# Filling the second half of the stacked attention keys by a Pool-queue DMA instead of a ScalarE copy, with the matching semaphore counts

A Trainium2 kernel in raw Bass, reviewed for correctness before it was run.

## The reference

~~~python
import math
import jax, jax.numpy as jnp
from jax import lax
import numpy as np
D_MODEL = 1024
BATCH = 1
SEQ = 512
DEPTH = 2
CHUNK = 64
N_EVEN = (DEPTH + 1) // 2
N_ODD = DEPTH // 2
RMS_EPS = 1e-6
ROPE_THETA = 10000.0
DN_HEADS = 4
DN_DK = 128
DN_DV = 128
DN_CONV = 4
DN_QK = DN_HEADS * DN_DK
DN_V = DN_HEADS * DN_DV
DIFF_HEADS = 4
DIFF_HD = 64
DIFF_QK = DIFF_HEADS * 2 * DIFF_HD
DIFF_V = DIFF_HEADS * 2 * DIFF_HD
Q_BLOCK = 128
IN0_SPLITS = (3 * DN_QK if DN_QK == DN_V else 2 * DN_QK + DN_V, DN_HEADS, DN_HEADS, DN_V, DIFF_QK, DIFF_QK, DIFF_V)
IN0_WIDTH = sum(IN0_SPLITS)
MIX0_OUT = DN_V + DIFF_V
CA_HEADS = 16
CA_HD = D_MODEL // CA_HEADS
CA_LEFT_CHUNKS = 8
REL_CLIP = 256
D_FF = 2816
FFN_CONV = 3
kernel_name = "hybrid_deltanet_diffattn_chunkband_convffn"
def rmsnorm(x, g):
    xf = x.astype(jnp.float32)
    y = xf * lax.rsqrt(jnp.mean(xf * xf, axis=-1, keepdims=True) + RMS_EPS)
    return (y * g.astype(jnp.float32)).astype(x.dtype)
def l2norm(x):
    return x * lax.rsqrt(jnp.sum(x * x, axis=-1, keepdims=True) + RMS_EPS)
def split_cols(t, sizes):
    return jnp.split(t, [int(v) for v in np.cumsum(sizes)[:-1]], axis=-1)
def causal_dwconv(x, w):
    K, C = w.shape
    return lax.conv_general_dilated(
        x, w[:, None, :].astype(x.dtype), window_strides=(1,), padding=[(K - 1, 0)],
        dimension_numbers=("NWC", "WIO", "NWC"), feature_group_count=C)
def rope_tables(S, dim):
    inv = 1.0 / (ROPE_THETA ** (jnp.arange(0, dim, 2, dtype=jnp.float32) / dim))
    ang = jnp.arange(S, dtype=jnp.float32)[:, None] * inv[None, :]
    return jnp.cos(ang), jnp.sin(ang)
def apply_rope(x, cos, sin):
    half = x.shape[-1] // 2
    x1 = x[..., :half].astype(jnp.float32)
    x2 = x[..., half:].astype(jnp.float32)
    return jnp.concatenate([x1 * cos - x2 * sin, x2 * cos + x1 * sin], axis=-1).astype(x.dtype)
def gated_deltanet(q, k, v, a, b, A_log, dt_bias):
    out_dtype = v.dtype
    Bsz, S, H, dk = q.shape
    dv = v.shape[-1]
    n = S // CHUNK
    q = l2norm(q.astype(jnp.float32)) * (dk ** -0.5)
    k = l2norm(k.astype(jnp.float32))
    v = v.astype(jnp.float32)
    beta = jax.nn.sigmoid(b.astype(jnp.float32))
    g = -jnp.exp(A_log.astype(jnp.float32)) * jax.nn.softplus(a.astype(jnp.float32) + dt_bias.astype(jnp.float32))
    def chunks(t):
        return t.reshape(Bsz, n, CHUNK, H, -1).transpose(0, 3, 1, 2, 4)
    qc, kc, vc = chunks(q), chunks(k), chunks(v)
    bc = beta.reshape(Bsz, n, CHUNK, H).transpose(0, 3, 1, 2)
    gcum = jnp.cumsum(g.reshape(Bsz, n, CHUNK, H).transpose(0, 3, 1, 2), axis=-1)
    tri = jnp.tril(jnp.ones((CHUNK, CHUNK), bool))
    strict = jnp.tril(jnp.ones((CHUNK, CHUNK), bool), -1)
    gdiff = gcum[..., :, None] - gcum[..., None, :]
    decay = jnp.where(tri, jnp.exp(jnp.where(tri, gdiff, 0.0)), 0.0)
    kk = jnp.einsum("bhnid,bhnjd->bhnij", kc, kc)
    Lmat = jnp.where(strict, bc[..., :, None] * kk * decay, 0.0) + jnp.eye(CHUNK, dtype=jnp.float32)
    rhs = jnp.concatenate([vc * bc[..., None], kc * (bc * jnp.exp(gcum))[..., None]], axis=-1)
    sol = lax.linalg.triangular_solve(Lmat, rhs, left_side=True, lower=True, unit_diagonal=True)
    u, w = sol[..., :dv], sol[..., dv:]
    qk = jnp.where(tri, jnp.einsum("bhnid,bhnjd->bhnij", qc, kc) * decay, 0.0)
    q_dec = qc * jnp.exp(gcum)[..., None]
    k_dec = kc * jnp.exp(gcum[..., -1:] - gcum)[..., None]
    g_last = jnp.exp(gcum[..., -1])
    def step(state, xs):
        u_i, w_i, qk_i, qd_i, kd_i, gl_i = xs
        v_new = u_i - jnp.einsum("bhck,bhkv->bhcv", w_i, state)
        o = jnp.einsum("bhck,bhkv->bhcv", qd_i, state) + jnp.einsum("bhij,bhjv->bhiv", qk_i, v_new)
        state = state * gl_i[..., None, None] + jnp.einsum("bhck,bhcv->bhkv", kd_i, v_new)
        return state, o
    xs = tuple(jnp.moveaxis(t, 2, 0) for t in (u, w, qk, q_dec, k_dec, g_last))
    state0 = jnp.zeros((Bsz, H, dk, dv), jnp.float32)
    _, o = lax.scan(step, state0, xs)
    return o.transpose(1, 0, 3, 2, 4).reshape(Bsz, S, H, dv).astype(out_dtype)
def diff_attention(q, k, v, lam):
    Bsz, S, H, _, Dh = q.shape
    nb = S // Q_BLOCK
    scale = Dh ** -0.5
    qb = q.reshape(Bsz, nb, Q_BLOCK, H, 2, Dh).transpose(1, 0, 2, 3, 4, 5)
    key_chunk = jnp.arange(S) // CHUNK
    def block(args):
        q_i, i = args
        s = jnp.einsum("bqhmd,bkhmd->bhmqk", q_i, k, preferred_element_type=jnp.float32) * scale
        q_chunk = (i * Q_BLOCK + jnp.arange(Q_BLOCK)) // CHUNK
        mask = key_chunk[None, :] <= q_chunk[:, None]
        p = jax.nn.softmax(jnp.where(mask, s, -jnp.inf), axis=-1)
        attn = p[:, :, 0] - lam * p[:, :, 1]
        return jnp.einsum("bhqk,bkhd->bqhd", attn, v.astype(jnp.float32))
    o = lax.map(block, (qb, jnp.arange(nb)))
    return o.transpose(1, 0, 2, 3, 4).reshape(Bsz, S, H, 2 * Dh).astype(v.dtype)
def chunk_band_attention(q, k, v, rel_bias):
    Bsz, S, H, Dh = q.shape
    n = S // CHUNK
    band = (CA_LEFT_CHUNKS + 1) * CHUNK
    pad = CA_LEFT_CHUNKS * CHUNK
    kp = jnp.pad(k, ((0, 0), (pad, 0), (0, 0), (0, 0)))
    vp = jnp.pad(v, ((0, 0), (pad, 0), (0, 0), (0, 0)))
    qi = jnp.arange(CHUNK)
    kj = jnp.arange(band)
    rel = kj[None, :] - pad - qi[:, None]
    bias = rel_bias.astype(jnp.float32)[:, jnp.clip(rel, -REL_CLIP, REL_CLIP) + REL_CLIP]
    qc = q.reshape(Bsz, n, CHUNK, H, Dh).transpose(1, 0, 2, 3, 4)
    scale = Dh ** -0.5
    def one(args):
        q_c, c = args
        k_b = lax.dynamic_slice_in_dim(kp, c * CHUNK, band, axis=1)
        v_b = lax.dynamic_slice_in_dim(vp, c * CHUNK, band, axis=1)
        s = jnp.einsum("bqhd,bkhd->bhqk", q_c, k_b, preferred_element_type=jnp.float32) * scale + bias
        valid = kj >= pad - c * CHUNK
        p = jax.nn.softmax(jnp.where(valid, s, -jnp.inf), axis=-1)
        return jnp.einsum("bhqk,bkhd->bqhd", p, v_b.astype(jnp.float32))
    o = lax.map(one, (qc, jnp.arange(n)))
    return o.transpose(1, 0, 2, 3, 4).reshape(Bsz, S, H * Dh).astype(v.dtype)
def conv_gated_mlp(h, w_in, conv_w, conv_b, w_out):
    gate, up = split_cols(h @ w_in, (D_FF, D_FF))
    gate = causal_dwconv(gate, conv_w) + conv_b
    return (jax.nn.silu(gate) * up) @ w_out
def setup_inputs(seed: int = 0) -> dict:
    key = jax.random.key(seed)
    ks = iter(jax.random.split(key, 40))
    def nrm(shape, scale):
        return jax.random.normal(next(ks), shape, jnp.float32) * scale
    def gain(shape):
        return 1.0 + nrm(shape, 0.02)
    dt = jnp.exp(jax.random.uniform(next(ks), (N_EVEN, DN_HEADS), jnp.float32, math.log(1e-3), math.log(1e-1)))
    return {
        "x": nrm((BATCH, SEQ, D_MODEL), 1.0),
        "even_norm_mix": gain((N_EVEN, D_MODEL)),
        "even_w_in": nrm((N_EVEN, D_MODEL, IN0_WIDTH), D_MODEL ** -0.5),
        "even_dn_conv": nrm((N_EVEN, DN_CONV, 2 * DN_QK + DN_V), DN_CONV ** -0.5),
        "even_dn_A_log": jnp.log(jax.random.uniform(next(ks), (N_EVEN, DN_HEADS), jnp.float32, 1.0, 16.0)),
        "even_dn_dt_bias": dt + jnp.log(-jnp.expm1(-dt)),
        "even_dn_norm": gain((N_EVEN, DN_DV)),
        "even_diff_lambda": nrm((N_EVEN, 4, DIFF_HD), 0.1),
        "even_diff_subln": gain((N_EVEN, 2 * DIFF_HD)),
        "even_w_out": nrm((N_EVEN, MIX0_OUT, D_MODEL), MIX0_OUT ** -0.5),
        "odd_norm_mix": gain((N_ODD, D_MODEL)),
        "odd_w_qkv": nrm((N_ODD, D_MODEL, 3 * CA_HEADS * CA_HD), D_MODEL ** -0.5),
        "odd_rel_bias": nrm((N_ODD, CA_HEADS, 2 * REL_CLIP + 1), 0.2),
        "odd_w_out": nrm((N_ODD, CA_HEADS * CA_HD, D_MODEL), (CA_HEADS * CA_HD) ** -0.5),
        "ffn_norm": gain((DEPTH, D_MODEL)),
        "ffn_w_in": nrm((DEPTH, D_MODEL, 2 * D_FF), D_MODEL ** -0.5),
        "ffn_conv_w": nrm((DEPTH, FFN_CONV, D_FF), FFN_CONV ** -0.5),
        "ffn_conv_b": nrm((DEPTH, D_FF), 0.01),
        "ffn_w_out": nrm((DEPTH, D_FF, D_MODEL), D_FF ** -0.5),
        "final_norm": gain((D_MODEL,)),
    }
def reference(x, even_norm_mix, even_w_in, even_dn_conv, even_dn_A_log, even_dn_dt_bias,
              even_dn_norm, even_diff_lambda, even_diff_subln, even_w_out,
              odd_norm_mix, odd_w_qkv, odd_rel_bias, odd_w_out,
              ffn_norm, ffn_w_in, ffn_conv_w, ffn_conv_b, ffn_w_out, final_norm):
    Bsz, S, _ = x.shape
    cos, sin = rope_tables(S, DIFF_HD)
    cos_b, sin_b = cos[:, None, None, :], sin[:, None, None, :]
    for i in range(DEPTH):
        if i % 2 == 0:
            e = i // 2
            h = rmsnorm(x, even_norm_mix[e])
            dn_qkv, dn_a, dn_b, dn_gate, fq, fk, fv = split_cols(h @ even_w_in[e], IN0_SPLITS)
            dn_qkv = jax.nn.silu(causal_dwconv(dn_qkv, even_dn_conv[e]))
            dq, dk, dvv = split_cols(dn_qkv, (DN_QK, DN_QK, DN_V))
            o_a = gated_deltanet(dq.reshape(Bsz, S, DN_HEADS, DN_DK), dk.reshape(Bsz, S, DN_HEADS, DN_DK),
                                 dvv.reshape(Bsz, S, DN_HEADS, DN_DV), dn_a, dn_b,
                                 even_dn_A_log[e], even_dn_dt_bias[e])
            o_a = rmsnorm(o_a, even_dn_norm[e]) * jax.nn.silu(dn_gate.reshape(Bsz, S, DN_HEADS, DN_DV))
            o_a = o_a.reshape(Bsz, S, DN_V)
            lam_init = 0.8 - 0.6 * math.exp(-0.3 * i)
            lp = even_diff_lambda[e].astype(jnp.float32)
            lam = jnp.exp(jnp.sum(lp[0] * lp[1])) - jnp.exp(jnp.sum(lp[2] * lp[3])) + lam_init
            qd = apply_rope(fq.reshape(Bsz, S, DIFF_HEADS, 2, DIFF_HD), cos_b, sin_b)
            kd = apply_rope(fk.reshape(Bsz, S, DIFF_HEADS, 2, DIFF_HD), cos_b, sin_b)
            o_b = diff_attention(qd, kd, fv.reshape(Bsz, S, DIFF_HEADS, 2 * DIFF_HD), lam)
            o_b = (rmsnorm(o_b, even_diff_subln[e]) * (1.0 - lam_init)).reshape(Bsz, S, DIFF_V)
            x = x + jnp.concatenate([o_a, o_b], axis=-1) @ even_w_out[e]
        else:
            o_i = i // 2
            h = rmsnorm(x, odd_norm_mix[o_i])
            cq, ck, cv = split_cols(h @ odd_w_qkv[o_i], (D_MODEL, D_MODEL, D_MODEL))
            shp = (Bsz, S, CA_HEADS, CA_HD)
            o_c = chunk_band_attention(cq.reshape(shp), ck.reshape(shp), cv.reshape(shp), odd_rel_bias[o_i])
            x = x + o_c @ odd_w_out[o_i]
        h = rmsnorm(x, ffn_norm[i])
        x = x + conv_gated_mlp(h, ffn_w_in[i], ffn_conv_w[i], ffn_conv_b[i], ffn_w_out[i])
    return rmsnorm(x, final_norm)
_drawn_inputs = setup_inputs
def setup_inputs(seed=0):
    import zlib
    import numpy as np
    out = dict(_drawn_inputs(seed))
    spreads = {}
    factors = {'even_dn_norm': 6.875,
     'even_diff_subln': 4.756,
     'odd_norm_mix': 8.0,
     'odd_rel_bias': 3.428,
     'ffn_norm': 3.089,
     'ffn_conv_b': 8.0,
     'final_norm': 2.828}
    for name, (base, spread) in spreads.items():
        noise = np.random.default_rng([zlib.crc32(name.encode()), seed]).standard_normal(out[name].shape)
        drawn = base * np.exp(spread * noise) if base else spread * noise
        out[name] = __import__('jax').numpy.asarray(drawn.astype(out[name].dtype))
    for name, factor in factors.items():
        out[name] = (out[name] * factor).astype(out[name].dtype)
    return out
~~~

## The kernel before

This version passed the check below.

Parts that the change does not touch are left out, as marked.

~~~python
import math
from contextlib import ExitStack
import numpy as np
import concourse.bass as bass
from concourse import mybir
F32 = mybir.dt.float32
R32 = mybir.dt.float32r
ALU = mybir.AluOpType
ACT = mybir.ActivationFunctionType
P = 128
S = 512
NB = S // P
D = 1024
KD = D // P
FF = 2816
JF = FF // P
HALVES = ((0, 12), (12, 10))
NH = 4
HD = 64
NPAIR = 8
EPS = 1e-6
QSCALE = HD ** -0.5
LAM_INIT = 0.8 - 0.6 * math.exp(0.0)
NEG = -1e30
REL = 256
GLEN = 640
ALPHA = 4
LINE = 40
C_Q, C_K, C_V, C_AB, C_GATE, C_FQ, C_FK, C_FV = 0, 512, 1024, 1536, 1544, 2056, 2568, 3080
PV_EVEN, PV_FFN, PV_ODD, PV_FIN, PV_DNC, PV_DNN, PV_SUB = 0, 8, 24, 32, 40, 88, 89
PV_CW = (P, 2 * P)
PV_CB = P + 66
PV_NORM = (PV_EVEN, PV_FFN, PV_ODD, PV_FFN + 8, PV_FIN)
C_ID, C_ONE, C_TRIU, C_STRICT, C_M16, C_M32, C_M64, C_M128, C_PERM = range(9)
C_COS, C_SIN, C_MASK = 9 * P, 9 * P + S, 9 * P + 2 * S
C_WIDTH = 9 * P + 3 * S
# ... lines 37 to 57 left out
_DN = [("sq_c", 0), ("grow", 1), ("gcol", 0), ("rk", 0), ("kk", 0), ("rq", 0), ("qk", 1), ("ktok", 0), ("vtok", 1),
# ... lines 59 to 62 left out
DN_JOBS = [(f"{n}{h}", h + 2 * b) for n, b in _DN for h in (0, 1)]
DIFF_JOBS = [(f"s{j}", j % 2) for j in range(8)] + [("vt", 2)] + [(f"t{b}", 2) for b in range(4)] + [("oc", 2), ("ro", 2), ("pv", 3)] \
    + [("rot_q", 0), ("rot_k", 1)]
ODD_JOBS = [(f"s{j}", j % 2) for j in range(8)] + [("vt", 2)] + [(f"t{j}", 2) for j in range(8)] + [("pv", 3)]
XT_JOBS = [(f"x{k}", k % 4) for k in range(KD)]
NORM_JOBS = [("col", 1), ("row", 0)]
AB_JOBS = [("abT", 2), ("ab", 3)]
# ... lines 70 to 85 left out
BANK = Bank()
# ... lines 87 to 103 left out
UNIT = {}
# ... lines 105 to 108 left out
UNITS = _at
def build(nc, T, out):
    ctx = ExitStack()
    with ctx:
        def sb(name, shape, dt=F32, where=ctx):
            return where.enter_context(nc.sbuf_tensor(name, shape, dt))
        sems = {}
        def sem(name):
            if name not in sems:
                sems[name] = ctx.enter_context(nc.semaphore(name))
# ... lines 119 to 139 left out
        qs = [sb(f"qs{m}", [P, S], R32, place) for m in (0, 1)]
        kh = [sb(f"kh{m}", [P, S], R32, place) for m in (0, 1)]
        kl = [sb(f"kl{m}", [P, 32 + S], R32, place)[:, 32:] for m in (0, 1)]
        place.close()
# ... lines 144 to 150 left out
        epsc = sb("epsc", [P, 1])
        half = (slice(0, HD), slice(HD, P))
        gall = sb("gall", [P, NH, NB], F32, ctx)
        ball = sb("ball", [P, NH, NB], F32, ctx)
# ... lines 155 to 183 left out
        mix = ExitStack()
        own = ("gC", "sqq", "sqk", "qh", "kh", "decT", "decN", "qd", "qkD", "N", "A", "At", "A2", "A2t", "U")
        d = [{}, {}]
        for n in ("gC", "sqq", "sqk", "qh", "kh", "decT", "decN", "qd"):
            for h in (0, 1):
                d[h][n] = sb(f"dn_{n}{h}", [P, S], F32, mix)[:, :]
        for h, n in ((0, "qT"), (0, "kT"), (0, "vT"), (1, "qT"), (1, "kT"), (1, "vT"), (0, "gN"), (1, "gN")):
            d[h][n] = sb(f"dn_{n}{h}", [P, S], F32, mix)[:, :]
        for n in own[8:]:
            for h in (0, 1):
                d[h][n] = sb(f"dn_{n}{h}", [P, S], F32, mix)[:, :]
        gh, gc, eg, be, nr, vn, st = [], [], [], [], [], [], []
        for h in (0, 1):
            for n in ("E32", "E64"):
                d[h][n] = dx[n, h]
            for new, old in (("gbc", "decT"), ("kd", "kh"), ("kbg", "qh"), ("vb", "decN"), ("E128", "N"),
                             ("A4", "A"), ("A4t", "At"), ("A8", "A2"), ("T", "decT"), ("Y", "A2t"), ("wT", "E32"),
                             ("u", "E64"), ("sqo", "qd"), ("on", "A")):
# ... lines 202 to 219 left out
        aq = sb("aq", [P, S], F32, att)
        ak = sb("ak", [P, S], F32, att)
        qc1 = sb("qc1", [P, S], F32, att)
        av = sb("av", [P, NB, P], F32, att)
# ... lines 224 to 248 left out
        xscr = nc.dram_tensor("x_kept", (P, KD, S), F32).ap()
        grow = nc.dram_tensor("rel_bias_rows", (16, GLEN), F32).ap()
        gscr = nc.dram_tensor("rel_bias_extended", (16, P, GLEN), F32).ap()
        acc = [ctx.enter_context(nc.psum_tensor(f"acc{n}", [P, S], F32)) for n in range(4)]
        R = [ctx.enter_context(nc.psum_tensor(f"R{n}", [P, S], F32)) for n in range(4)]
# ... lines 254 to 277 left out
        ONE = KD * P
        def units_split_act(act, s, g, n=2 * ONE):
            act.wait_ge(sem(f"raw_full{s}"), 32 * (g + 1))
            if not (isinstance(g, int) and g == 0):
                act.wait_ge(sem(f"tile_full{s}"), 2 * g)
            nc.scalar.activation(wh[s][:, 0:n], raw[s][:, 0:n], ACT.Copy).then_inc(sem(f"w_head{s}"), 1)
        def units_split_dve(dve, s, g, n=2 * ONE):
            dve.wait_ge(sem(f"w_head{s}"), g + 1)
            nc.vector.tensor_tensor(wl[s][:, 0:n], raw[s][:, 0:n], wh[s][:, 0:n].bitcast(F32),
                                    ALU.subtract).then_inc(sem(f"w_tail{s}"), 1)
        def rest_split_act(act):
            nc.scalar.activation(wh[1][:, ONE:], raw[1][:, ONE:], ACT.Copy).then_inc(sem("rest_head"), 1)
        def rest_split_dve(dve, n):
            dve.wait_ge(sem("rest_head"), n + 1)
# ... lines 292 to 362 left out
        def _(pool):
# ... lines 364 to 369 left out
            pdma(dtb[:, :], T["even_dn_dt_bias"].broadcast_to([P, NH]))
            pdma(alog[:, :], T["even_dn_A_log"].broadcast_to([P, NH]))
            pdma(lp[:, :], T["even_diff_lambda"].rearrange("a b c -> a (b c)").broadcast_to([P, 256]))
            for s in (0, 1):
                pool.memset(cb[s][:, 0:ALPHA], 0.0).then_inc(sem("zeros"), 1)
            pool.memset(epsc[:, :], EPS).then_inc(sem("zeros"), 1)
            def sum_squares(norm):
                if norm > 1:
                    read(pool, f"norm{norm - 1}", "col", 0)
                pool.memset(ssum[:, :], 0.0).then_inc(sem("ssum"), 1)
                with pool.Fori(0, KD // 2) as i:
                    for s in (0, 1):
                        pool.wait_ge(sem("sq_full"), 2 * i + (KD * norm + s + 1))
                        pool.wait_ge(sem("ssum"), 2 * i + (9 * norm + s + 1))
                        pool.tensor_tensor(ssum[:, :], ssum[:, :], sq[s][:, :], ALU.add).then_inc(sem("ssum"), 1)
            pool.memset(ssum[:, :], 0.0).then_inc(sem("ssum"), 9)
            pool.wait_ge(sem("x_kept"), 16)
            pool.wait_ge(sem("m_tail"), KD)
            pool.dma_start(rb, T["odd_rel_bias"][0]).then_inc(sem("rb_in"), 16)
            pool.wait_ge(sem("rb_in"), 16)
            pool.tensor_copy(fx[:, 255:GLEN - 1], rb[:, 0:384]).then_inc(sem("fx"), 1)
            pool.tensor_copy(fx[:, 0:255], rb[:, 0:1].broadcast_to([16, 255])).then_inc(sem("fx"), 1)
            pool.memset(fx[:, GLEN - 1:GLEN], 0.0).then_inc(sem("fx"), 1)
            pool.wait_ge(sem("fx"), 3)
            pool.dma_start(grow, fx).then_inc(sem("fx_out"), 16)
            pool.wait_ge(sem("fx_out"), 16)
            for p in range(NH // 2):
                for h in (0, 1):
                    e = d[h]
                    pool.wait_ge(sem(f"gate_full{h}"), p + 1)
                    if p:
                        read(pool, "dn", "o1", p - 1)
                    pool.tensor_copy(e["gC"], e["gN"]).then_inc(sem(f"gC_full{h}"), 1)
                for h in (0, 1):
                    pool.wait_ge(sem(f"eT{h}"), p + 1)
                    pool.tensor_tensor(blk(d[h]["decT"]), blk(d[h]["decT"]), rows(triu), ALU.mult)\
                        .then_inc(sem(f"decT{h}"), 1)
                    pool.wait_ge(sem(f"eN{h}"), p + 1)
                    pool.tensor_tensor(blk(d[h]["decN"]), blk(d[h]["decN"]), rows(cblk(C_STRICT)), ALU.mult)\
                        .then_inc(sem(f"decN{h}"), 1)
                for h in (0, 1):
                    e = d[h]
                    pool.wait_ge(sem(f"N{h}"), p + 1)
                    pool.tensor_tensor(blk(e["A"]), blk(e["N"]), rows(cblk(C_M16)), ALU.mult).then_inc(sem(f"A_E{h}"), 1)
                for h in (0, 1):
                    e = d[h]
                    read(pool, "dn", f"rq{h}", p)
                    read(pool, "dn", f"grow{h}", p)
                    pool.tensor_tensor(e["qd"], e["qd"], e["qh"], ALU.mult).then_inc(sem(f"qd{h}"), 1)
                for h in (0, 1):
                    e = d[h]
                    for n, m in (("E32", C_M32), ("E64", C_M64), ("E128", C_M128)):
                        if n == "E128":
                            pool.wait_ge(sem(f"A_E{h}"), 4 * p + 3)
                        pool.tensor_tensor(blk(e[n]), blk(e["N"]), rows(cblk(m)), ALU.mult)\
                            .then_inc(sem(f"A_E{h}"), 1)
            def key_tails(n):
                for m in (0, 1):
                    pool.wait_ge(sem("k_head"), 2 * n + (m + 1))
                    if m:
                        pool.wait_ge(sem("k_tail"), 2 * n + 1)
                    pool.tensor_tensor(kl[m][half[m], :], ak[half[m], :], kh[m][half[m], :].bitcast(F32),
                                       ALU.subtract).then_inc(sem("k_tail"), 1)
                pool.wait_ge(sem("k_tail"), 2 * n + 2)
            def clear_tails(n):
                for m in (0, 1):
                    pool.memset(kl[m][half[1 - m], :].bitcast(F32), 0.0).then_inc(sem("kl_zero"), 1)
                    pool.wait_ge(sem("kl_zero"), n + m + 1)
            pool.wait_ge(sem("conv"), 12 * NH)
            pool.wait_ge(sem("A_E1"), 4 * (NH // 2))
            clear_tails(0)
            with pool.Fori(0, NH) as i:
                for n in (0, 1):
                    pool.wait_ge(sem("acc_free0"), 2 * i + (2 * UNIT["diff"] + n + 1))
                    pool.tensor_tensor(qc[n][:, :], qr[n][:, :], cst[:, C_COS:C_COS + S], ALU.mult)\
                        .then_inc(sem("qc_full"), 1)
                pool.wait_ge(sem("qc_full"), 2 * i + 2)
                key_tails(i)
            pool.wait_ge(sem("oc_tail"), NH)
            for k in range(0, KD, 2):
                pool.dma_start(x[:, k:k + 2, :], xscr[:, k:k + 2, :]).then_inc(sem("x_back"), 16)
            sum_squares(1)
            for h in range(16):
                pool.dma_start(gscr[h, :, :], grow[h:h + 1, :].broadcast_to([P, GLEN])).then_inc(sem("bias_rows"), 16)
                pool.wait_ge(sem("bias_rows"), 16 * h + 16)
            sum_squares(2)
            def load_bias(m, head):
                row = gscr[bass.ds(head, 1), :, :]
                for p0, p1, n in ((0, 64, 448), (64, P, S)):
                    src = bass.AP(tensor=row.tensor, offset=row.offset + (127 + p0 * (GLEN - 1)),
                                  ap=[[GLEN - 1, p1 - p0], [1, n]])
                    pool.dma_start(gb[m][p0:p1, 0:n], src).then_inc(sem(f"gb_full{m}"), 16)
            for m in (0, 1):
                pool.memset(gb[m][0:64, 448:S], NEG).then_inc(sem("gb_mask"), 1)
                load_bias(m, m)
                pool.wait_ge(sem(f"mconv{m}"), 2 * JF // 2)
            pool.wait_ge(sem("gb_mask"), 2)
            clear_tails(2)
            key_tails(NH)
            with pool.Fori(1, NPAIR) as i:
                for m in (0, 1):
                    read(pool, "odd", f"s{4 * m + 3}", i - 1)
                    load_bias(m, 2 * i + m)
                key_tails(i + NH)
            sum_squares(3)
            sum_squares(4)
        @block.tensor
        def _(pe):
            def job(phase, name, i, first=True):
                b, n = BANK.use(phase, name, i)
                if not (isinstance(n, int) and n == 0):
                    pe.wait_ge(sem(f"R{b}_read"), n)
                return R[b]
            def done(ins, phase, name, i):
                b, _ = BANK.use(phase, name, i)
                ins.then_inc(sem(f"R{b}_full"), 1)
            def mm3(o, ah_, al_, bh_, bl_, first, last):
                nc.tensor.matmul(o, ah_, bh_, start=first, stop=False)
                nc.tensor.matmul(o, ah_, bl_, start=False, stop=False)
# ... lines 489 to 558 left out
            def dn_pair(p, fill):
# ... lines 560 to 596 left out
                spread("rk", "sqk", "dk")
                step("kk", "kh", "kh", ["rk"])
                spread("rq", "sqq", "dq")
                step("qk", "kh", "qh", ["rq"])
                step("ktok", "kh", None)
                step("vtok", "vT", None)
                step("At", "A", None, need=[("A_E", 4 * p + 1)])
# ... lines 604 to 621 left out
                    t = slice(b * P, (b + 1) * P)
                    for h in (0, 1) if b else ():
                        e = d[h]
                        read(pe, "dn", f"kv{b - 1}{h}", p)
                        if b == 1:
                            read(pe, "dn", f"wT{h}", p)
                        r = job("dn", f"ws{b}{h}", p)
                        done(nc.tensor.matmul(r[:, 0:P], e["wT"][:, t], st[h][:, :], start=True, stop=True),
                             "dn", f"ws{b}{h}", p)
                        nc.tensor.matmul(o[h][:, t], st[h][:, :], e["qd"][:, t], start=True, stop=False)
                    if b:
                        run(fill, 2)
                    for h in (0, 1):
                        e = d[h]
                        if b:
                            read(pe, "dn", f"ws{b}{h}", p)
                        else:
                            pe.wait_ge(sem(f"vn{h}"), p + 1)
                        if b < NB - 1:
                            r = job("dn", f"kv{b}{h}", p)
                            done(nc.tensor.matmul(r[:, 0:P], e["kd"][:, t], vn[h][:, :], start=True, stop=True),
                                 "dn", f"kv{b}{h}", p)
                        if b == 0:
                            o.append(job("dn", f"o{h}", p))
                            pe.wait_ge(sem(f"qd{h}"), p + 1)
                            read(pe, "dn", f"qk{h}", p)
                        last = nc.tensor.matmul(o[h][:, t], vn[h][:, :], e["qkD"][:, t], start=(b == 0), stop=True)
                        if b == NB - 1:
                            done(last, "dn", f"o{h}", p)
                        else:
                            last.then_inc(sem(f"o_step{h}"), 1)
                    run(fill, 2)
                run(fill)
                for h in (0, 1):
                    pe.wait_ge(sem(f"sqo_dn{h}"), p + 1)
                    r = job("dn", f"oc{h}", p)
                    done(token_sums(r, 0, d[h]["sqo"]), "dn", f"oc{h}", p)
                spread("ro", "sqo", "do")
            def rope_products(i):
                for n, nm_ in enumerate(("rot_q", "rot_k")):
                    pe.wait_ge(sem("acc_free0"), 2 * i + (2 * UNIT["diff"] + n + 3))
                    r = job("diff", nm_, i)
                    done(nc.tensor.matmul(r[:, :], cblk(C_PERM), qr[n][:, :], start=True, stop=True),
                         "diff", nm_, i)
            def attention(ph, i, fill, more=True):
                diff = ph == "diff"
                items = [(m, b) for b in range(NB) for m in (0, 1)] if diff else \
                    [(m, b) for m in (0, 1) for b in range(NB)]
                trs = [b for b in range(NB)] if diff else list(range(8))
                o = None
                per = 4 if diff else 8
                for t in range(8 + 4):
                    if t < 8:
                        m, b = items[t]
                        r = job(ph, f"s{t}", i)
                        if b == 0:
                            n = i if diff else i + NH
                            if m == 0:
                                pe.wait_ge(sem("kl_zero"), 2 if diff else 4)
                            for name in ("q_tail", "k_copy", "k_tail"):
                                pe.wait_ge(sem(name), 2 * n + (m + 1))
                        w = slice(0, (b + 1) * P)
                        nc.tensor.matmul(r[:, w], qs[m][:, b * P:(b + 1) * P], kh[m][:, w], start=True, stop=False)
                        done(nc.tensor.matmul(r[:, w], qs[m][:, b * P:(b + 1) * P], kl[m][:, w], start=False,
                                              stop=True), ph, f"s{t}", i)
                    if t == 1:
                        pe.wait_ge(sem("acc_free1"), 2 * i + (2 * UNIT[ph] + 2))
                        r = job(ph, "vt", i)
                        for b in range(NB):
                            last = nc.tensor.transpose(r[:, b * P:(b + 1) * P], vf[:, b * P:(b + 1) * P], ident)
                        done(last, ph, "vt", i)
                    run(fill, 2 if t < 8 else 1)
                    z = (t - 3) // 2 if diff and (t - 3) % 2 == 0 else t - 2 if not diff else -1
                    if 0 <= z < per:
                        b = z if diff else items[z][1]
                        pe.wait_ge(sem("pn_" + ph), per * i + z + 1)
                        r = job(ph, f"t{z}", i)
                        for k in range(b + 1):
                            last = nc.tensor.transpose(r[:, k * P:(k + 1) * P], pn[z % 2][:, k * P:(k + 1) * P], ident)
                        done(last, ph, f"t{z}", i)
                    y = (t - 4) // 2 if diff and (t - 4) % 2 == 0 else t - 3 if not diff else -1
                    if 0 <= y < per:
                        b = y if diff else items[y][1]
                        if o is None:
                            o = job(ph, "pv", i)
                        read(pe, ph, f"t{y}", i)
                        if diff:
                            dst, vc = o[:, b * P:(b + 1) * P], slice(0, P)
                        else:
                            m = items[y][0]
                            dst, vc = o[HD * m:HD * m + HD, b * P:(b + 1) * P], slice(HD * m, HD * m + HD)
                        for k in range(b + 1):
                            last = nc.tensor.matmul(dst, av[:, k, vc], pT[y % 2][:, k * P:(k + 1) * P],
                                                    start=(k == 0), stop=(k == b))
                        if y == per - 1:
                            done(last, ph, "pv", i)
                        else:
                            last.then_inc(sem("pv_" + ph), 1)
                    if t == 9 and diff and more:
                        rope_products(i)
                run(fill)
                if diff:
                    pe.wait_ge(sem("sqo_diff"), i + 1)
                    r = job(ph, "oc", i)
                    done(token_sums(r, 0, osd), ph, "oc", i)
                    pe.wait_ge(sem("do_diff"), i + 1)
                    r = job(ph, "ro", i)
                    done(nc.tensor.matmul(r[:, :], ones, osd[:, :], start=True, stop=True), ph, "ro", i)
            def attn_units(g):
                return both(features(0, g, (mh, ml)), features(1, g, (mh, ml), tiles=1))
            def out_terms(base, heads, last, srcwait):
                for s in (0, 1):
                    begin(s, base)
                    ws = [w[s][:, :].rearrange("p (t k n) -> p t k n", t=2, k=KD) for w in (wh, wl)]
                    for t in (0, 1) if s == 0 else (0,):
                        for k in heads:
                            if (s, t) == (0, 0):
                                srcwait(k)
                            ins = mm3(acc[2 * s + t][:, :], ws[0][:, t, k, :], ws[1][:, t, k, :],
                                      oh[:, k, :], ol[:, k, :], k == 0, k == last)
                            if k == last:
# ... lines 743 to 819 left out
        def _(act):
            A = nc.scalar.activation
            def x_tile(norm, k, s):
                g = pv[:, bass.ds(k + PV_NORM[norm], 1)]
                if norm < 4:
                    A(dyn(mh, k), dyn(x, k), ACT.Copy, scale=g).then_inc(sem("m_head"), 1)
                settled(act, ("ssum", k + max(9 * norm, 1)))
                A(sq[s][:, :], dyn(x, k), ACT.Square).then_inc(sem("sq_full"), 1)
                if norm == 4:
                    settled(act, ("sq_full", k + (KD * norm + 1)))
                    A(dyn(x, k), dyn(x, k), ACT.Copy, scale=g).then_inc(sem("x_gain"), 1)
            def norm_roots(n):
                if n:
                    act.wait_ge(sem("rstd"), n)
                r = full(act, f"norm{n}", "col", 0)
                free(A(sdc[:, :], r[:, 0:NB], ACT.Sqrt, bias=epsc[:, :], scale=1.0 / D), f"norm{n}", "col", 0)
            def adma(dst, src):
                act.dma_start(dst, src).then_inc(sem("pa_in"), 16)
            def rows_in(src, r0):
                adma(prow[r0:r0 + src.shape[0], 0, :], src)
            v = "(k p) -> k p"
            rows_in(T["even_norm_mix"][0].rearrange(v, p=P), PV_EVEN)
            for l in (0, 1):
                rows_in(T["ffn_norm"][l].rearrange(v, p=P), PV_FFN + 8 * l)
            rows_in(T["odd_norm_mix"][0].rearrange(v, p=P), PV_ODD)
            rows_in(T["final_norm"].rearrange(v, p=P), PV_FIN)
            rows_in(T["even_dn_conv"][0].rearrange("t (k p) -> (t k) p", p=P), PV_DNC)
            rows_in(T["even_dn_norm"], PV_DNN)
            rows_in(T["even_diff_subln"], PV_SUB)
            act.dma_start(abw[:, :, :], T["even_w_in"][0].rearrange("(k p) n -> p k n", p=P)[:, :, C_AB:C_AB + 8])\
                .then_inc(sem("abw_in"), 16)
            for b in range(NB):
                act.wait_ge(sem(f"x_in{b}"), 16)
                A(xsq[:, b, :], xin[:, b, :], ACT.Square, accum_out=ss0[:, b:b + 1]).then_inc(sem("sq_full"), 2)
            act.wait_ge(sem("zeros"), 3)
            act.wait_ge(sem("sq_full"), 2 * NB)
            A(sdc[:, :], ss0[:, :], ACT.Sqrt, bias=epsc[:, :], scale=1.0 / D).then_inc(sem("root0"), 1)
            units_split_act(act, 0, 0)
            act.wait_ge(sem("pv_copied"), 1)
            for k in range(KD):
                read(act, "xt", f"x{k}", 0)
                A(mh[:, k, :], xs[:, k, :], ACT.Copy, scale=pv[:, k:k + 1]).then_inc(sem("m_head"), 1)
            units_split_act(act, 1, 0)
            act.wait_ge(sem("abw_in"), 16)
            A(abh[:, :, :], abw[:, :, :], ACT.Copy).then_inc(sem("ab_head"), 1)
            def silu(i, c, dst):
                act.wait_ge(sem("conv"), 12 * i + (4 * c + 4))
                A(dst, cta[(3 * i + c) % 2][:, :], ACT.Silu).then_inc(sem("silu"), 1)
            def dn_evac(i, g):
                h, p = i % 2, i // 2
                e = d[h]
                yield silu(i, 0, e["qT"])
                silu(i, 1, e["kT"])
                act.wait_ge(sem("silu"), 3 * i + 2)
                if p:
                    full(act, "dn", f"rq{h}", p - 1)
                for n, src in (("sqq", "qT"), ("sqk", "kT")):
                    A(e[n], e[src], ACT.Square).then_inc(sem(f"{n}{h}"), 1)
                yield
                yield units_split_act(act, 0, g + 1)
                yield silu(i, 2, e["vT"])
                act.wait_ge(sem("acc_free1"), 2 * g + 2)
                A(e["gN"], e["gN"], ACT.Silu).then_inc(sem(f"gate_full{h}"), 1)
                yield
                yield units_split_act(act, 1, g + 1, ONE if i == NH - 1 else 2 * ONE)
            def stack(ph, i):
                n = i if ph == "diff" else i + NH
                for m in (0, 1):
                    own, other = half[m], half[1 - m]
                    if ph == "diff":
                        act.wait_ge(sem("roped"), 2 * i + 2)
                    else:
                        act.wait_ge(sem("acc_free0"), 2 * i + (2 * UNIT["odd"] + 2))
                    A(qs[m][own, :], aq[own, :], ACT.Copy).then_inc(sem("q_head"), 1)
                    A(kh[m][own, :], ak[own, :], ACT.Copy).then_inc(sem("k_head"), 1)
                    A(kh[m][other, :], ak[own, :], ACT.Copy).then_inc(sem("k_copy"), 1)
            def feat_evac(ph, i, g):
                yield
                yield units_split_act(act, 0, g + 1)
                if ph == "odd":
                    yield stack(ph, i)
                yield
                yield units_split_act(act, 1, g + 1, ONE)
            def chained(*gens):
                for g in gens:
                    yield from g
            def copy_out(name, dst, p):
                for h in (0, 1):
                    r = full(act, "dn", f"{name}{h}", p)
                    free(A(d[h][dst], r[:, :], ACT.Copy), "dn", f"{name}{h}", p)
            def dn_pair(p, evac):
                for h in (0, 1):
                    r = full(act, "dn", f"sq_c{h}", p)
                    free(A(nr[h][:, 0:2, :], r[:, 0:2 * NB].rearrange("p (a b) -> p a b", a=2), ACT.Sqrt,
                           bias=epsc[:, :]), "dn", f"sq_c{h}", p)
                for h in (0, 1):
                    e = d[h]
                    act.wait_ge(sem(f"gc{h}"), p + 1)
                    A(eg[h][:, :], gc[h][:, :], ACT.Exp).then_inc(sem(f"eg{h}"), 1)
                    r = full(act, "dn", f"grow{h}", p)
                    act.wait_ge(sem(f"dm{h}"), p + 1)
                    free(A(e["qd"], r[:, :], ACT.Exp), "dn", f"grow{h}", p)
                    A(e["decN"], e["decN"], ACT.Exp, scale=-1.0).then_inc(sem(f"eN{h}"), 1)
                    A(e["decT"], e["decT"], ACT.Exp).then_inc(sem(f"eT{h}"), 1)
                copy_out("At", "At", p)
                copy_out("A2", "A2", p)
                next(evac, 0)
                copy_out("A4", "A4", p)
                next(evac, 0)
                next(evac, 0)
                copy_out("A8", "A8", p)
                copy_out("T16", "T", p)
                next(evac, 0)
                copy_out("T32", "T", p)
                next(evac, 0)
                next(evac, 0)
                copy_out("T64", "T", p)
                for _ in range(3):
                    next(evac, 0)
                copy_out("wT", "wT", p)
                next(evac, 0)
                for h in (0, 1):
                    r = full(act, "dn", f"o{h}", p)
                    A(d[h]["sqo"], r[:, :], ACT.Square).then_inc(sem(f"sqo_dn{h}"), 1)
                for h in (0, 1):
                    r = full(act, "dn", f"oc{h}", p)
                    free(A(nr[h][:, 4, :], r[:, 0:NB], ACT.Sqrt, bias=epsc[:, :], scale=1.0 / P), "dn", f"oc{h}", p)
                next(evac, 0)
                next(evac, 0)
            for _ in dn_evac(0, 0):
                pass
            act.wait_ge(sem("ab_in"), 1)
            A(abt[1][:, :, :], abt[1][:, :, :], ACT.Exp, scale=-1.0).then_inc(sem("ab_e"), 1)
            A(abt[2][:, :, :], abz[:, :, 4:8], ACT.Exp, scale=-1.0).then_inc(sem("ab_e"), 1)
            A(alog[:, :], alog[:, :], ACT.Exp).then_inc(sem("ab_e"), 1)
# ... lines 955 to 962 left out
            def attention(ph, i, o0, evac, more=True):
# ... lines 964 to 967 left out
                for t in range(8 + 4):
# ... lines 969 to 977 left out
                    if t == 1:
                        r = full(act, ph, "vt", i)
                        free(A(av[:, :, :], blk(r[:, :]), ACT.Copy), ph, "vt", i)
                    z = (t - 3) // 2 if diff and (t - 3) % 2 == 0 else t - 2 if not diff else -1
                    if 0 <= z < per:
                        b = z if diff else items[z][1]
                        pv_wait(ph, i, z, per)
                        r = full(act, ph, f"t{z}", i)
                        free(A(pT[z % 2][:, 0:(b + 1) * P], r[:, 0:(b + 1) * P], ACT.Copy), ph, f"t{z}", i)
                    if t == 0 and diff:
                        read(act, "dn", "o1", 1)
                        A(dyn(oh, i), dyn(om, i), ACT.Copy).then_inc(sem("oc_head"), 1)
                    if t == 8:
                        next(evac, 0)
# ... lines 992 to 994 left out
                if diff:
# ... lines 996 to 1003 left out
                    settled(act, is_full(ph, "ro", i))
                    free(A(osd[:, :], R[2][:, :], ACT.Copy, scale=sub8[:, :]), ph, "ro", i)
                    settled(act, is_read(ph, "pv", i))
                    A(dyn(oh, i + o0), osb[:, :], ACT.Copy).then_inc(sem("o_head"), 1)
                else:
                    settled(act, is_full(ph, "pv", i))
                    A(dyn(oh, i + o0), R[3][:, :], ACT.Copy).then_inc(sem("o_head"), 1)
                next(evac, 0)
                next(evac, 0)
# ... lines 1013 to 1030 left out
            def mlp(layer, norm_after, last):
                for n, (j0, count) in enumerate(HALVES):
                    g0 = UNIT[f"in{layer}{n}"]
                    base = 11 * layer + 6 * n
                    with act.Fori(0, count // 2) as i:
                        for s in (0, 1):
# ... lines 1037 to 1043 left out
                            settled(act, ("prod", 2 * i + (2 * base + s + 1)))
                            A(dyn(ah, 2 * i + s), pd[s][:, :], ACT.Copy).then_inc(sem("a_head"), 1)
                            units_split_act(act, s, i + (g0 + 1))
                    g0 = UNIT[f"ff{layer}{n}"]
# ... lines 1048 to 1073 left out
        def _(dve):
            V = nc.vector
# ... lines 1076 to 1148 left out
            def query_tails(ph, i):
                n = i if ph == "diff" else i + NH
                for m in (0, 1):
                    dve.wait_ge(sem("q_head"), 2 * n + (m + 1))
                    V.tensor_tensor(qs[m][half[1 - m], :], aq[half[m], :], qs[m][half[m], :].bitcast(F32),
                                    ALU.subtract).then_inc(sem("q_tail"), 1)
            def att_evac(ph, i, g):
                diff = ph == "diff"
# ... lines 1157 to 1163 left out
                else:
# ... lines 1165 to 1168 left out
                    dve.wait_ge(sem("tile_full0"), 2 * g + 2)
                    V.tensor_tensor(ak[:, :], acc[1][:, :], rstd[:, :], ALU.mult).then_inc(sem("acc_free0"), 1)
                yield
                yield units_split_dve(dve, 0, g + 1)
# ... lines 1173 to 1181 left out
            def rope(i):
                for n, (name, dst) in enumerate((("rot_q", aq), ("rot_k", ak))):
                    b, u = BANK.use("diff", name, i - 1)
                    dve.wait_ge(sem(f"R{b}_full"), u + 1)
# ... lines 1186 to 1190 left out
            def dn_pair(p, evac):
                def own(ins, name, n):
                    ins.then_inc(sem(name), 1)
                    dve.wait_ge(sem(name), n)
# ... lines 1195 to 1200 left out
                for h in (0, 1):
                    e = d[h]
                    read(dve, "dn", f"sq_c{h}", p)
                    own(V.reciprocal(nr[h][:, 2:4, :], nr[h][:, 0:2, :]), f"inv{h}", p + 1)
                    V.tensor_tensor(blk(e["sqk"]), rows(ident), cols(nr[h][:, 3, :]), ALU.mult)\
                        .then_inc(sem(f"dk{h}"), 1)
                for h in (0, 1):
# ... lines 1208 to 1210 left out
                    read(dve, "dn", f"gcol{h}", p)
                    own(V.tensor_tensor(gc[h][:, 2 * NB:], gc[h][:, NB:2 * NB], gc[h][:, 0:NB], ALU.subtract),
                        f"gc{h}", p + 1)
                    r = full(dve, "dn", f"grow{h}", p)
                    own(V.tensor_tensor(blk(e["decT"]), blk(r[:, :]), cols(gc[h][:, 0:NB]), ALU.subtract),
                        f"diffs{h}", 2 * p + 1)
                    own(V.tensor_scalar(e["decN"], e["decT"], 0.0, None, ALU.max), f"diffs{h}", 2 * p + 2)
                    V.tensor_scalar(e["decT"], e["decT"], 0.0, None, ALU.min).then_inc(sem(f"dm{h}"), 1)
                for h in (0, 1):
                    e = d[h]
                    r = full(dve, "dn", f"rk{h}", p)
                    free(V.tensor_tensor(e["kh"], r[:, :], e["kT"], ALU.mult), "dn", f"rk{h}", p)
                    V.tensor_tensor(blk(e["sqq"]), rows(ident), cols(nr[h][:, 2, :]), ALU.mult)\
                        .then_inc(sem(f"dq{h}"), 1)
                for h in (0, 1):
# ... lines 1226 to 1229 left out
                    dve.wait_ge(sem(f"decN{h}"), p + 1)
                    own(V.tensor_tensor(e["N"], e["N"], e["decN"], ALU.mult), f"N{h}", p + 1)
                for h in (0, 1):
                    e = d[h]
# ... lines 1234 to 1314 left out
                for h in (0, 1):
                    e = d[h]
                    read(dve, "dn", f"oc{h}", p)
                    own(V.reciprocal(nr[h][:, 5, :], nr[h][:, 4, :]), f"inv_o{h}", p + 1)
                    V.tensor_tensor(blk(e["sqo"]), rows(ident), cols(nr[h][:, 5, :]), ALU.mult)\
                        .then_inc(sem(f"do{h}"), 1)
# ... lines 1321 to 1545 left out
_INS = ["x", "even_norm_mix", "even_w_in", "even_dn_conv", "even_dn_A_log", "even_dn_dt_bias", "even_dn_norm",
        "even_diff_lambda", "even_diff_subln", "even_w_out", "odd_norm_mix", "odd_w_qkv", "odd_rel_bias",
        "odd_w_out", "ffn_norm", "ffn_w_in", "ffn_conv_w", "ffn_conv_b", "ffn_w_out", "final_norm"]
def kernel(**inputs):
# ... lines 1550 to 1557 left out
    for name, a in given.items():
        arrays[f"in_{name}"] = a
        aps[name] = nc.dram_tensor(f"in_{name}", a.shape, _mybir.dt.from_np(a.dtype), kind="ExternalInput").ap()
    out = nc.dram_tensor("out_0", (S, D), _mybir.dt.float32, kind="ExternalOutput").ap()
# ... lines 1562 to 1565 left out
~~~

## The change

Each attention trip needs the rounded key head in both partition halves of `kh[m]`, so that one matmul can meet the query's head and tail rows together. ScalarE used to write both halves with two activations. This version keeps the first activation and lets the Pool queue copy the finished half across partitions by DMA, which takes two activations per trip off ScalarE. The DMA signals `k_copy` in steps of 16, and TensorE's wait is rescaled to match.

~~~diff
--- before.py
+++ after.py
@@ -425,8 +425,9 @@
                             .then_inc(sem(f"A_E{h}"), 1)
             def key_tails(n):
                 for m in (0, 1):
                     pool.wait_ge(sem("k_head"), 2 * n + (m + 1))
+                    pool.dma_start(kh[m][half[1 - m], :], kh[m][half[m], :]).then_inc(sem("k_copy"), 16)
                     if m:
                         pool.wait_ge(sem("k_tail"), 2 * n + 1)
                     pool.tensor_tensor(kl[m][half[m], :], ak[half[m], :], kh[m][half[m], :].bitcast(F32),
                                        ALU.subtract).then_inc(sem("k_tail"), 1)
@@ -677,10 +678,11 @@
                         if b == 0:
                             n = i if diff else i + NH
                             if m == 0:
                                 pe.wait_ge(sem("kl_zero"), 2 if diff else 4)
-                            for name in ("q_tail", "k_copy", "k_tail"):
+                            for name in ("q_tail", "k_tail"):
                                 pe.wait_ge(sem(name), 2 * n + (m + 1))
+                            pe.wait_ge(sem("k_copy"), 32 * n + 16 * (m + 1))
                         w = slice(0, (b + 1) * P)
                         nc.tensor.matmul(r[:, w], qs[m][:, b * P:(b + 1) * P], kh[m][:, w], start=True, stop=False)
                         done(nc.tensor.matmul(r[:, w], qs[m][:, b * P:(b + 1) * P], kl[m][:, w], start=False,
                                               stop=True), ph, f"s{t}", i)
@@ -884,16 +886,15 @@
                 yield units_split_act(act, 1, g + 1, ONE if i == NH - 1 else 2 * ONE)
             def stack(ph, i):
                 n = i if ph == "diff" else i + NH
                 for m in (0, 1):
-                    own, other = half[m], half[1 - m]
+                    own = half[m]
                     if ph == "diff":
                         act.wait_ge(sem("roped"), 2 * i + 2)
                     else:
                         act.wait_ge(sem("acc_free0"), 2 * i + (2 * UNIT["odd"] + 2))
                     A(qs[m][own, :], aq[own, :], ACT.Copy).then_inc(sem("q_head"), 1)
                     A(kh[m][own, :], ak[own, :], ACT.Copy).then_inc(sem("k_head"), 1)
-                    A(kh[m][other, :], ak[own, :], ACT.Copy).then_inc(sem("k_copy"), 1)
             def feat_evac(ph, i, g):
                 yield
                 yield units_split_act(act, 0, g + 1)
                 if ph == "odd":
~~~

## The check

The check is the build for the chip, then a run in the instruction-level simulator with its race detector on. The run must end, and the outputs must be finite and agree with the reference within bounds. The ways it can end:

A. it passes
B. a data race: two accesses to the same memory (SBUF, PSUM or DRAM) that nothing orders, a PSUM bank conflict among them
C. a semaphore race: a wait that different increments can meet, or an increment or clear that is not ordered with a wait and can change what the wait sees
D. deadlock or hang: instructions wait on each other for ever, whether the build finds the cycle, the simulator stops, or the run times out
E. NaN or inf turns up in an output or on the way
F. wrong values: finite, but they differ from the reference by more than the check allows
G. a read of memory that was never written or still holds another tile's data, or an access out of bounds
H. the build refuses the kernel: no space, an operand or instruction that the hardware rules do not allow, or a check of the builder such as low-precision accumulation
I. the chip stops the program with an error

## The review, before the run

**Counts.** `key_tails(n)` runs for n = 0..3 in the diff phase and 4..11 in the odd phase. Each call issues two DMAs of +16, so `k_copy` stands at 32n before trip n and 32n+32 after it. TensorE waits for `32 * n + 16 * (m + 1)`, which is 32n+16 for m=0 and 32n+32 for m=1. The totals agree over all 12 trips, and the last value is 384. The register arithmetic has the same form as other loop waits.

**The meaning of the m=0 wait (least trust).** Pool does the following in one call:
- it waits for `k_head` 2n+1 and starts DMA 0 (`kh[0]`);
- it runs the `kl[0]` subtraction;
- it waits for `k_head` 2n+2 and starts DMA 1 (`kh[1]`).

Nothing between the two starts waits on `k_copy`. The `k_tail` wait under `if m:` comes after the second `dma_start`, and it concerns only the subtraction. The second `k_head` comes from ScalarE, which needs nothing from DMA 0. Both DMAs can therefore be in flight together on one semaphore.

The Trainium skill's DMA page says that a DMA's 16 arrives as separate +1 writes from engines that finish independently. It also says that two DMAs sharing a semaphore can fill an intermediate count between them. At n=0, TensorE's wait for 16 can be met by 10 increments of DMA 0 and 6 of DMA 1. The `s0` matmul would then read `kh[0][64:128]` while part of it is still old.

Only the wait for 32n+32 is sound, because it needs every increment. In the diff phase m=0 and m=1 are t=0 and t=1. In the odd phase m=1 first appears at t=4, so t=0..3 all rest on the ambiguous count. Issue from one Pool queue does not make the first 16 increments those of DMA 0.

The old code was safe because both increments were +1 from in-order ScalarE instructions. Elsewhere the visible kernel avoids this pattern: `x_in{b}` has one semaphore per block, `gb_full{m}` one per slot, and `bias_rows` is waited on after each DMA. A `k_copy` semaphore per m, or a Pool wait on 32n+16 before the second start, would repair it.

**Reuse of `kh`.** DMA n+1 starts after `k_head` of trip n+1. The old copy followed that same ScalarE write, so whatever protected the previous matmuls' reads still does so transitively. The DMA's read of the own half precedes the next ScalarE overwrite through TensorE's 32n+32 wait and the score jobs. Apart from the m=0 count, no new conflict is visible.

**Reads of `ak`.** ScalarE's last read is now `k_head`. Pool's subtraction waits on `k_head`, so `k_tail` covers both readers. A wait on the old `k_copy` counts in an omitted part would be a further problem, but none is shown.

**`kl`, `qs`.** Their writers and waits are unchanged, and `kl_zero` is still waited for.

**Operands.** Source and destination are both [64, 512] float32r, in opposite partition halves, with partitions in dim 0. The skill's DMA page counts a float32r destination as a cast, which only the GpSimd queue may do, and that is the queue used. The 64 rows divide by 16, so all 16 engines take part.

**Numerics.** The old copy rounded `ak[own]` to float32r. The new one copies that already rounded value, so the result is the same if the data has landed.

**Deadlock.** Pool needs only `k_head` before it starts a DMA, ScalarE does not wait on `k_copy` in `stack`, and TensorE's targets are reachable. No cycle appears.

**NaN or unwritten memory.** A premature first read could meet old bytes of the shared region, but the ordering fault should be reported before any value matters.

Chances: A 17%, B 9%, C 65%, D 1%, E 1%, F 2%, G 1%, H 3%, I 1%.

Forecast: C.

## The result

The version failed with a semaphore race.

~~~text
SemaphoreRace: PE (I-2220) waits for semaphore $148 k_copy >= 16, which can be met by Pool (I-564) (incremented it to 16) and also by Pool (I-567) (incremented it to 32): on hardware the wait may pass after either.
~~~

## The repair

A later version passed the same check. Against the failing version:

~~~diff
--- before.py
+++ after.py
@@ -420,23 +420,23 @@
                     e = d[h]
                     for n, m in (("E32", C_M32), ("E64", C_M64), ("E128", C_M128)):
                         if n == "E128":
                             pool.wait_ge(sem(f"A_E{h}"), 4 * p + 3)
                         pool.tensor_tensor(blk(e[n]), blk(e["N"]), rows(cblk(m)), ALU.mult)\
                             .then_inc(sem(f"A_E{h}"), 1)
             def key_tails(n):
                 for m in (0, 1):
                     pool.wait_ge(sem("k_head"), 2 * n + (m + 1))
-                    pool.dma_start(kh[m][half[1 - m], :], kh[m][half[m], :]).then_inc(sem("k_copy"), 16)
                     if m:
                         pool.wait_ge(sem("k_tail"), 2 * n + 1)
                     pool.tensor_tensor(kl[m][half[m], :], ak[half[m], :], kh[m][half[m], :].bitcast(F32),
                                        ALU.subtract).then_inc(sem("k_tail"), 1)
+                    pool.dma_start(kh[m][half[1 - m], :], kh[m][half[m], :]).then_inc(sem(f"k_copy{m}"), 16)
                 pool.wait_ge(sem("k_tail"), 2 * n + 2)
             def clear_tails(n):
                 for m in (0, 1):
                     pool.memset(kl[m][half[1 - m], :].bitcast(F32), 0.0).then_inc(sem("kl_zero"), 1)
                     pool.wait_ge(sem("kl_zero"), n + m + 1)
             pool.wait_ge(sem("conv"), 12 * NH)
             pool.wait_ge(sem("A_E1"), 4 * (NH // 2))
             clear_tails(0)
             with pool.Fori(0, NH) as i:
@@ -675,19 +675,19 @@
                     if t < 8:
                         m, b = items[t]
                         r = job(ph, f"s{t}", i)
                         if b == 0:
                             n = i if diff else i + NH
                             if m == 0:
                                 pe.wait_ge(sem("kl_zero"), 2 if diff else 4)
                             for name in ("q_tail", "k_tail"):
                                 pe.wait_ge(sem(name), 2 * n + (m + 1))
-                            pe.wait_ge(sem("k_copy"), 32 * n + 16 * (m + 1))
+                            pe.wait_ge(sem(f"k_copy{m}"), 16 * (n + 1))
                         w = slice(0, (b + 1) * P)
                         nc.tensor.matmul(r[:, w], qs[m][:, b * P:(b + 1) * P], kh[m][:, w], start=True, stop=False)
                         done(nc.tensor.matmul(r[:, w], qs[m][:, b * P:(b + 1) * P], kl[m][:, w], start=False,
                                               stop=True), ph, f"s{t}", i)
                     if t == 1:
                         pe.wait_ge(sem("acc_free1"), 2 * i + (2 * UNIT[ph] + 2))
                         r = job(ph, "vt", i)
                         for b in range(NB):
                             last = nc.tensor.transpose(r[:, b * P:(b + 1) * P], vf[:, b * P:(b + 1) * P], ident)
~~~

## Which parts matter

Each of these was run through the same check:

- only the part of the repair at lines 429 to 429 (from `pool.dma_start(kh[m][half[1 - m], :], kh[m][half[m], :]).then_inc(sem(`) of the failing version: deadlocked ("DeadlockException: Deadlock detected! / simulate(): machine quiescent with 14 timeline(s) still parked — deadlock: /   core 0 I-2214: parked on DeviceAcquire { device: Engine { engine: PE, component: WAIT_STAGE }, role: OTHER, parts: DeviceParts { mask: 65535, mode: 0 } }")
- only the part of the repair at lines 434 to 434 (from `pool.wait_ge(sem("k_tail"), 2 * n + 2)`) of the failing version: failed with a data race ("RaceCondition: Single-core race (core 0) / WRITE(kh0) without proper synchronization with prior op WRITE(kh0) that updates k_copy to 16, but this WRITE only waited on k_copy >= 0. Both are SDMA packets (numbered per (queue, engine) ring, over the whole run, in the order their producers registered them): prior is packets on SWDGE queue 0 (qPoolDynamic) engines 0,1,2,3,4,5,6,7,8,9,10,11,12,13,14,15 (#8 on engine 0); current is packets on SWDGE queue 0 (qPoolDynamic) engines 0,1,2,3,4,5,6,7,8,9,10,11,12,13,14,15 (#9 on engine 0): same ring (engine 0), but n")
- only the part of the repair at lines 684 to 684 (from `pe.wait_ge(sem("k_copy"), 32 * n + 16 * (m + 1))`) of the failing version: deadlocked ("DeadlockException: Deadlock detected! / simulate(): machine quiescent with 14 timeline(s) still parked — deadlock: /   core 0 I-2220: parked on DeviceAcquire { device: Engine { engine: PE, component: WAIT_STAGE }, role: OTHER, parts: DeviceParts { mask: 65535, mode: 0 } }")
- the repair without its part at lines 429 to 429 (from `pool.dma_start(kh[m][half[1 - m], :], kh[m][half[m], :]).then_inc(sem(`) of the failing version: failed with a data race ("RaceCondition: Single-core race (core 0) / WRITE(kh0) without proper synchronization with prior op WRITE(kh0) that updates k_copy to 16, but this WRITE only waited on k_copy >= 0. Both are SDMA packets (numbered per (queue, engine) ring, over the whole run, in the order their producers registered them): prior is packets on SWDGE queue 0 (qPoolDynamic) engines 0,1,2,3,4,5,6,7,8,9,10,11,12,13,14,15 (#8 on engine 0); current is packets on SWDGE queue 0 (qPoolDynamic) engines 0,1,2,3,4,5,6,7,8,9,10,11,12,13,14,15 (#9 on engine 0): same ring (engine 0), but n")
- the repair without its part at lines 434 to 434 (from `pool.wait_ge(sem("k_tail"), 2 * n + 2)`) of the failing version: deadlocked ("DeadlockException: Deadlock detected! / simulate(): machine quiescent with 14 timeline(s) still parked — deadlock: /   core 0 I-2214: parked on DeviceAcquire { device: Engine { engine: PE, component: WAIT_STAGE }, role: OTHER, parts: DeviceParts { mask: 65535, mode: 0 } }")
- the repair without its part at lines 684 to 684 (from `pe.wait_ge(sem("k_copy"), 32 * n + 16 * (m + 1))`) of the failing version: deadlocked ("DeadlockException: Deadlock detected! / simulate(): machine quiescent with 14 timeline(s) still parked — deadlock: /   core 0 I-2220: parked on DeviceAcquire { device: Engine { engine: PE, component: WAIT_STAGE }, role: OTHER, parts: DeviceParts { mask: 65535, mode: 0 } }")

## Why

**The fault.** `key_tails(n)` issues `pool.dma_start(kh[m][half[1 - m], :], kh[m][half[m], :]).then_inc(sem("k_copy"), 16)` for m=0 and m=1 on one semaphore. TensorE then reads `kh[0]` after `pe.wait_ge(sem("k_copy"), 32 * n + 16 * (m + 1))`. For m=0 that is a count in the middle of the pair.

The message names `k_copy >= 16`. The formula gives 16 only for n=0, m=0, which is the first trip. In code order Pool waits for `k_head` 1, starts DMA 0, issues the `kl[0]` subtraction, waits for `k_head` 2 and starts DMA 1. The wait for `k_tail` comes after that second start, and no Pool wait shown names `k_copy`. ScalarE raises `k_head` twice without waiting for either DMA, so both can be in flight.

Each DMA's 16 is the sum of increments from engines that finish separately. A count of 16 may be 10 from DMA 0 and 6 from DMA 1, with `kh[0]` incomplete. The tool says this as I-564 "incremented it to 16" and I-567 "incremented it to 32", either of which can meet the wait. The m=1 wait, 32n+32, needs both DMAs of the trip in full, as long as no DMA of the next trip has started.

**The repair.** The semaphore becomes `k_copy{m}`, and TensorE waits for `16 * (n + 1)`. Each semaphore now receives one DMA per trip, so the count for one `m` cannot be filled by the DMA of the other. This is a cure: the wait now means that the DMA it names has landed. It depends on the DMA of trip n+1 starting only after TensorE has passed the wait of trip n. Part of that chain runs through omitted lines, but the repaired version passed.

**What the part runs show.** The pieces at 429 and 434 are the removal and the reinsertion of one line, so no piece stands alone.

- Only 429, and the repair without 434, leave no DMA at all. TensorE's wait, later in the code than `key_tails`, then has no shown incrementer, and the program deadlocked at I-2214. That is six below I-2220, which fits three `key_tails` call sites with two DMAs each.
- Only 684 waits on `k_copy{m}` while the DMAs raise `k_copy`. The repair without 684 does the reverse. Both stop at I-2220, and in both no shown instruction raises the semaphore waited on.
- Only 434, and the repair without 429, issue the copy twice. The race reported is WRITE(kh0) against WRITE(kh0), in the same ring. It comes from the duplicate and is not the original fault, but it shows that the checker takes no completion order from one queue for two writes of the same bytes.

So the new name must be used on both sides, and the old DMA must go.

**Not settled.** The repair also moves the DMA below the subtraction. No run keeps the DMA in its old place and only renames the semaphore. By the code the move is not needed: for m=1 it adds a wait on `k_tail`, which is not raised by a DMA and so does not separate the two copies. Renaming alone should be the smaller repair (not run). A Pool wait for `k_copy` at 32n+16 before the second start should be another (not run).

Dropping ScalarE's copy, the `own = half[m]` edit and the `q_tail`/`k_tail` waits have nothing to do with the fault. The old scheme had the same two-step count, but its increments were +1 each from two ScalarE activations in order, so each count named one instruction.

## On a chip

Yes, it could do harm: the Trainium skill's page "DMA: Bandwidth & Descriptors" reports, as observed on trn2, that two DMAs in flight on one semaphore let a wait pass early and leave some partitions stale. Here the first score matmul could read part of the copied half of `kh[0]` before it lands, which on later trips of the same phase would still hold the previous trip's keys, and no wait shown would hold the matmul back. How often the timing of this kernel would allow it was not run.

## The review in hindsight

The review was right in cause and letter. The deciding step was to list what Pool does between the two `dma_start` calls and to find that "Nothing between the two starts waits on `k_copy`". It did not stop at the totals, which agree (32 per trip, 384 in all), but asked which increments could make up 32n+16.

It also separated the sound wait, 32n+32, from the ambiguous one and named the trip-zero count of 16, the value in the tool's message. Its remark about issue from one Pool queue fits the part runs that report a race within one ring: the checker takes no completion order from the queue for two writes of the same bytes. It named a semaphore per m as the repair, which is the scheme that passed. Its alternative, a Pool wait before the second start, was not run. No real flaw shows in its steps.

## What to carry to other kernels

When a copy moves from a compute engine to a DMA, multiplying the wait by 16 may not be enough. A count raised by the compute instructions of one in-order engine names one instruction, whereas a partial count of two DMAs in flight names neither. For every wait below the full total, look for a wait between the two DMA starts that keeps the second from starting before the first has landed; issue on the same queue does not provide it. Otherwise wait for the full total, or give each in-flight buffer its own semaphore; change the increment and the wait together, and check that a DMA on that semaphore which the wait does not count cannot start before the counted ones have landed and been waited for.
